# State-space phase: backward half of the masked weights staged in two PSUM banks, with the ScalarE and VectorE waits and the order of the group loop rearranged

A Trainium2 kernel in raw Bass, reviewed for correctness before it was run.

## The reference

~~~python
import math
import jax, jax.numpy as jnp
from jax import lax
import numpy as np
D_MODEL = 1024
BATCH = 1
SEQ = 1024
DEPTH = 2
N_MIXERS = 2
N_A_LAYERS = (DEPTH + 1) // 2
N_B_LAYERS = DEPTH // 2
A_HEADS = 16
A_HEAD_DIM = 64
A_WIDTH = A_HEADS * A_HEAD_DIM
DILATION_PAIRS = ((128, 1), (512, 4), (2048, 16))
N_DIL = len(DILATION_PAIRS)
A_QBLOCK = 128
A_IN_COLS = N_DIL * 3 * A_WIDTH + A_WIDTH
SSM_INNER = 2 * D_MODEL
SSM_HEAD_DIM = 64
SSM_HEADS = SSM_INNER // SSM_HEAD_DIM
SSM_STATE = 128
SSM_GROUPS = 4
SSM_CONV = 5
SSM_CHUNK = 128
SSM_CONV_DIM = SSM_INNER + 2 * SSM_GROUPS * SSM_STATE
SSM_IN_COLS = SSM_INNER + SSM_CONV_DIM + 2 * SSM_HEADS
DEEPNORM_ALPHA = (2 * DEPTH) ** 0.25
DEEPNORM_BETA = (8 * DEPTH) ** -0.25
LN_EPS = 1e-5
RMS_EPS = 1e-5
kernel_name = "hybrid_dilated_attn_ssd_encoder"
def _layer_norm(x, g, b):
    xf = x.astype(jnp.float32)
    mu = jnp.mean(xf, axis=-1, keepdims=True)
    var = jnp.mean(jnp.square(xf - mu), axis=-1, keepdims=True)
    y = (xf - mu) * lax.rsqrt(var + LN_EPS) * g.astype(jnp.float32) + b.astype(jnp.float32)
    return y.astype(x.dtype)
def _rms_norm(x, g):
    xf = x.astype(jnp.float32)
    y = xf * lax.rsqrt(jnp.mean(jnp.square(xf), axis=-1, keepdims=True) + RMS_EPS)
    return (y * g.astype(jnp.float32)).astype(x.dtype)
def _alibi_slopes(n):
    return jnp.asarray(2.0 ** (-8.0 * (np.arange(n, dtype=np.float32) + 1.0) / n), dtype=jnp.float32)
def _dilated_group(q, k, v, window, dil, slopes):
    bsz, s, h, dh = q.shape
    length = s // dil
    radius = window // (2 * dil)
    qb = math.gcd(length, A_QBLOCK)
    nblk = length // qb
    span = qb + 2 * radius
    def to_sub(t):
        return t.reshape(bsz, length, dil, h, dh).transpose(0, 2, 3, 1, 4)
    qs = to_sub(q).reshape(bsz, dil, h, nblk, qb, dh)
    pad = ((0, 0), (0, 0), (0, 0), (radius, radius), (0, 0))
    kp = jnp.pad(to_sub(k), pad)
    vp = jnp.pad(to_sub(v), pad)
    idx = np.arange(nblk)[:, None] * qb + np.arange(span)[None, :]
    kb = kp[:, :, :, idx]
    vb = vp[:, :, :, idx]
    scores = jnp.einsum('bdhnqe,bdhnke->bdhnqk', qs, kb).astype(jnp.float32) / math.sqrt(dh)
    delta = np.arange(span)[None, :] - radius - np.arange(qb)[:, None]
    keypos = np.arange(nblk)[:, None, None] * qb + np.arange(span)[None, None, :] - radius
    valid = (np.abs(delta)[None] <= radius) & (keypos >= 0) & (keypos < length)
    dist = jnp.asarray(np.abs(delta) * dil, dtype=jnp.float32)
    alibi = -slopes[:, None, None] * dist[None]
    scores = jnp.where(valid, scores + alibi[None, None, :, None], -jnp.inf)
    m = jnp.max(scores, axis=-1, keepdims=True)
    p = jnp.exp(scores - m)
    z = jnp.sum(p, axis=-1, keepdims=True)
    o = jnp.einsum('bdhnqk,bdhnke->bdhnqe', p.astype(v.dtype), vb) / z.astype(v.dtype)
    lse = (m + jnp.log(z))[..., 0]
    o = o.reshape(bsz, dil, h, length, dh).transpose(0, 3, 1, 2, 4).reshape(bsz, s, h, dh)
    lse = lse.reshape(bsz, dil, h, length).transpose(0, 3, 1, 2).reshape(bsz, s, h)
    return o, lse
def _dilated_attention_mixer(h, w_in, w_out):
    bsz, s, _ = h.shape
    proj = h @ w_in
    qkv = proj[..., :N_DIL * 3 * A_WIDTH].reshape(bsz, s, N_DIL, 3, A_HEADS, A_HEAD_DIM)
    gate = proj[..., N_DIL * 3 * A_WIDTH:]
    slopes = _alibi_slopes(A_HEADS)
    outs, lses = [], []
    for g, (window, dil) in enumerate(DILATION_PAIRS):
        o, l = _dilated_group(qkv[:, :, g, 0], qkv[:, :, g, 1], qkv[:, :, g, 2], window, dil, slopes)
        outs.append(o)
        lses.append(l)
    wts = jax.nn.softmax(jnp.stack(lses, axis=-1), axis=-1).astype(h.dtype)
    o = jnp.einsum('bshg,bshgd->bshd', wts, jnp.stack(outs, axis=3))
    y = o.reshape(bsz, s, A_WIDTH) * jax.nn.silu(gate)
    return y @ w_out
def _segsum_exp(a_cum):
    t = a_cum.shape[-1]
    mask = np.tril(np.ones((t, t), dtype=bool))
    diff = a_cum[..., :, None] - a_cum[..., None, :]
    return jnp.where(mask, jnp.exp(jnp.where(mask, diff, 0.0)), 0.0)
def _ssd_scan(x, dt, a, bm, cm):
    bsz, s, h, p = x.shape
    g, n = bm.shape[-2:]
    rep = h // g
    nc = s // SSM_CHUNK
    xf = x.astype(jnp.float32)
    xg = (xf * dt[..., None]).reshape(bsz, nc, SSM_CHUNK, g, rep, p)
    bc = bm.astype(jnp.float32).reshape(bsz, nc, SSM_CHUNK, g, n)
    cc = cm.astype(jnp.float32).reshape(bsz, nc, SSM_CHUNK, g, n)
    ac = (dt * a).reshape(bsz, nc, SSM_CHUNK, h).transpose(0, 3, 1, 2)
    a_cum = jnp.cumsum(ac, axis=-1)
    lmat = _segsum_exp(a_cum).reshape(bsz, g, rep, nc, SSM_CHUNK, SSM_CHUNK)
    cb = jnp.einsum('bclgn,bcsgn->bgcls', cc, bc)
    y_diag = jnp.einsum('bgrcls,bcsgrp->bclgrp', cb[:, :, None] * lmat, xg)
    decay_states = jnp.exp(a_cum[..., -1:] - a_cum).reshape(bsz, g, rep, nc, SSM_CHUNK)
    states = jnp.einsum('bcsgn,bgrcs,bcsgrp->bcgrpn', bc, decay_states, xg)
    chunk_decay = jnp.moveaxis(jnp.exp(a_cum[..., -1]).reshape(bsz, g, rep, nc), 3, 0)
    def step(hstate, inp):
        dec, st = inp
        return hstate * dec[..., None, None] + st, hstate
    h0 = jnp.zeros((bsz, g, rep, p, n), jnp.float32)
    _, h_prev = lax.scan(step, h0, (chunk_decay, jnp.moveaxis(states, 1, 0)))
    h_prev = jnp.moveaxis(h_prev, 0, 1)
    out_decay = jnp.exp(a_cum).reshape(bsz, g, rep, nc, SSM_CHUNK)
    y_off = jnp.einsum('bclgn,bcgrpn,bgrcl->bclgrp', cc, h_prev, out_decay)
    return (y_diag + y_off).reshape(bsz, s, h, p)
def _ssd_mixer(h, w_in, conv_w, conv_b, dt_bias, a_log, d_skip, norm_w, w_out):
    bsz, s, _ = h.shape
    proj = h @ w_in
    z = proj[..., :SSM_INNER]
    xbc = proj[..., SSM_INNER:SSM_INNER + SSM_CONV_DIM]
    dt_raw = proj[..., SSM_INNER + SSM_CONV_DIM:].astype(jnp.float32)
    half = SSM_CONV // 2
    xbc = lax.conv_general_dilated(
        xbc, conv_w[:, None, :].astype(xbc.dtype), window_strides=(1,), padding=[(half, half)],
        dimension_numbers=('NWC', 'WIO', 'NWC'), feature_group_count=SSM_CONV_DIM)
    xbc = jax.nn.silu(xbc + conv_b)
    xs = xbc[..., :SSM_INNER].reshape(bsz, s, SSM_HEADS, SSM_HEAD_DIM)
    bm = xbc[..., SSM_INNER:SSM_INNER + SSM_GROUPS * SSM_STATE].reshape(bsz, s, SSM_GROUPS, SSM_STATE)
    cm = xbc[..., SSM_INNER + SSM_GROUPS * SSM_STATE:].reshape(bsz, s, SSM_GROUPS, SSM_STATE)
    dtb = dt_bias.astype(jnp.float32)
    dt_f = jax.nn.softplus(dt_raw[..., :SSM_HEADS] + dtb[0])
    dt_b = jax.nn.softplus(dt_raw[..., SSM_HEADS:] + dtb[1])
    a = -jnp.exp(a_log.astype(jnp.float32))
    y_f = _ssd_scan(xs, dt_f, a[0], bm, cm)
    flip = lambda t: jnp.flip(t, axis=1)
    y_b = flip(_ssd_scan(flip(xs), flip(dt_b), a[1], flip(bm), flip(cm)))
    y = y_f + y_b + d_skip.astype(jnp.float32)[:, None] * xs.astype(jnp.float32)
    y = y.astype(h.dtype).reshape(bsz, s, SSM_INNER) * jax.nn.silu(z)
    y = _rms_norm(y, norm_w)
    return y @ w_out
def setup_inputs(seed: int = 0) -> dict:
    key = jax.random.key(seed)
    ks = jax.random.split(key, 20)
    f32 = jnp.float32
    nrm = lambda k, shape, scale: jax.random.normal(k, shape, f32) * scale
    x = jax.random.normal(ks[0], (BATCH, SEQ, D_MODEL), f32)
    c = jax.random.normal(ks[1], (BATCH, D_MODEL), f32)
    ada_w = nrm(ks[2], (DEPTH, D_MODEL, 3 * D_MODEL), D_MODEL ** -0.5)
    ada_b = nrm(ks[3], (DEPTH, 3 * D_MODEL), 0.02)
    ln_g = 1.0 + nrm(ks[4], (DEPTH, D_MODEL), 0.02)
    ln_b = nrm(ks[5], (DEPTH, D_MODEL), 0.02)
    a_w_in = nrm(ks[6], (N_A_LAYERS, D_MODEL, A_IN_COLS), D_MODEL ** -0.5)
    a_w_out = nrm(ks[7], (N_A_LAYERS, A_WIDTH, D_MODEL), DEEPNORM_BETA * A_WIDTH ** -0.5)
    b_w_in = nrm(ks[8], (N_B_LAYERS, D_MODEL, SSM_IN_COLS), D_MODEL ** -0.5)
    b_conv_w = nrm(ks[9], (N_B_LAYERS, SSM_CONV, SSM_CONV_DIM), SSM_CONV ** -0.5)
    b_conv_b = nrm(ks[10], (N_B_LAYERS, SSM_CONV_DIM), 0.02)
    dt0 = jnp.exp(jax.random.uniform(ks[11], (N_B_LAYERS, 2, SSM_HEADS), f32,
                                     math.log(1e-3), math.log(1e-1)))
    b_dt_bias = dt0 + jnp.log(-jnp.expm1(-dt0))
    b_a_log = jnp.log(jax.random.uniform(ks[12], (N_B_LAYERS, 2, SSM_HEADS), f32, 1.0, 16.0))
    b_d = 1.0 + nrm(ks[13], (N_B_LAYERS, SSM_HEADS), 0.02)
    b_norm_w = 1.0 + nrm(ks[14], (N_B_LAYERS, SSM_INNER), 0.02)
    b_w_out = nrm(ks[15], (N_B_LAYERS, SSM_INNER, D_MODEL), DEEPNORM_BETA * SSM_INNER ** -0.5)
    return {"x": x, "c": c, "ada_w": ada_w, "ada_b": ada_b, "ln_g": ln_g, "ln_b": ln_b,
            "a_w_in": a_w_in, "a_w_out": a_w_out,
            "b_w_in": b_w_in, "b_conv_w": b_conv_w, "b_conv_b": b_conv_b,
            "b_dt_bias": b_dt_bias, "b_a_log": b_a_log, "b_d": b_d,
            "b_norm_w": b_norm_w, "b_w_out": b_w_out}
def reference(x, c, ada_w, ada_b, ln_g, ln_b, a_w_in, a_w_out,
              b_w_in, b_conv_w, b_conv_b, b_dt_bias, b_a_log, b_d, b_norm_w, b_w_out):
    cond = jax.nn.silu(c)
    for i in range(DEPTH):
        mod = cond @ ada_w[i] + ada_b[i]
        shift, scale, gate = jnp.split(mod, 3, axis=-1)
        h = x * (1.0 + scale[:, None, :]) + shift[:, None, :]
        j = i // N_MIXERS
        if i % N_MIXERS == 0:
            y = _dilated_attention_mixer(h, a_w_in[j], a_w_out[j])
        else:
            y = _ssd_mixer(h, b_w_in[j], b_conv_w[j], b_conv_b[j], b_dt_bias[j],
                           b_a_log[j], b_d[j], b_norm_w[j], b_w_out[j])
        x = _layer_norm(DEEPNORM_ALPHA * x + gate[:, None, :] * y, ln_g[i], ln_b[i])
    return x
_drawn_inputs = setup_inputs
def setup_inputs(seed=0):
    import zlib
    import numpy as np
    out = dict(_drawn_inputs(seed))
    spreads = {}
    factors = {'ada_b': 4.64, 'b_conv_b': 8.0, 'b_d': 8.0, 'b_norm_w': 8.0}
    for name, (base, spread) in spreads.items():
        noise = np.random.default_rng([zlib.crc32(name.encode()), seed]).standard_normal(out[name].shape)
        drawn = base * np.exp(spread * noise) if base else spread * noise
        out[name] = __import__('jax').numpy.asarray(drawn.astype(out[name].dtype))
    for name, factor in factors.items():
        out[name] = (out[name] * factor).astype(out[name].dtype)
    return out
~~~

## The kernel before

This version passed the check below.

Parts that the change does not touch are left out, as marked.

~~~python
from contextlib import ExitStack
import concourse.bass as bass
from concourse import mybir
F32 = mybir.dt.float32
F32R = mybir.dt.float32r
ALU = mybir.AluOpType
ACT = mybir.ActivationFunctionType
P = 128
SEQ = 1024
D = 1024
KT = D // P
HALF = 512
DEPTH = 2
ALPHA = (2 * DEPTH) ** 0.25
LN_EPS = 1e-5
RMS_EPS = 1e-5
HEADS, HD = 16, 64
PAIRS = HEADS // 2
DILS = (1, 4, 16)
RADIUS = 64
MASKED = -2.0 ** 100
KC0 = SEQ + 2 * RADIUS
VT2, Q2, K2, VT0, Q0, K0, GATE, VT1, Q1, K1 = range(10)
FIRST_TILES = (VT0, Q0, K0, VT1, Q1, K1)
LAST_TILES = (VT2, Q2, K2, GATE)
TILE_GROUP = {VT2: (2, 2), Q2: (2, 0), K2: (2, 1), VT0: (0, 2), Q0: (0, 0), K0: (0, 1),
              VT1: (1, 2), Q1: (1, 0), K1: (1, 1)}
UNITS = 20
# ... lines 29 to 81 left out
def attention_phase(nc, io, keep):
    with ExitStack() as ctx:
        def sb(name, shape, dt=F32):
            return ctx.enter_context(nc.sbuf_tensor(name, shape, dt))
        def ps(name, shape):
            return ctx.enter_context(nc.psum_tensor(name, shape, F32))
        def sem(name):
            return nc.alloc_semaphore(name)
# ... lines 90 to 94 left out
        with nc.sbuf_tensor("y_last", [P, 2, SEQ], F32R) as y_last:
            pass
        qk2 = sb("qk2", [P, 2, SEQ])
        with nc.sbuf_tensor("a_slot", [P, 2 * SEQ], F32) as a_slot:
# ... lines 99 to 102 left out
        with nc.sbuf_tensor("w_third", [P, KT, P], F32R) as w_third_hi:
            pass
        qT1 = sb("qT1", [P, SEQ])
        with nc.sbuf_tensor("w_third_lo", [P, KT, P], F32R) as w_third_lo:
# ... lines 107 to 126 left out
        AR = 4
        a_ring = [nw[:, 2 * i:2 * i + 2].rearrange("p a c -> p (a c)") for i in range(AR - 1)] + [a_slot[:]]
        QUARTER = 2 * P
# ... lines 130 to 133 left out
        EIGHTH = 3 * D // 8
        n_rows = nw[:, 3:6].rearrange("p a c -> p (a c)").rearrange("p (k c) -> p k c", k=KT)
        n_acc = n_rows[:, 0, :]
        NE = EIGHTH // P
# ... lines 138 to 141 left out
        PAIR_BANKS = [tp[:, i % 2, 4 * (i // 2):4 * (i // 2) + 4] for i in range(KT // 2)]
        FIRST_BANKS = [b[:, i] for b in (pp, sp_, op) for i in range(2)]
# ... lines 144 to 153 left out
        MT = SEQ // P
# ... lines 155 to 189 left out
        DUOS = UNITS // 2
        V_AT = {1: 2, 4: 0, 8: 1}
# ... lines 192 to 202 left out
        T_EVENTS = t_events(V_AT)
        NT = len(T_EVENTS)
        T_AT = {e: n for n, e in enumerate(T_EVENTS)}
        T_LAST = {e: n for n, e in enumerate(t_events({1: 2}, True))}
        T0 = 4
        CZ_IN = 16 * 3
# ... lines 209 to 213 left out
        def programs(block, after):
            @block.sync
            def _(sp):
# ... lines 217 to 313 left out
                sp.dma_start(bcol[:, 1, 2 * KT:3 * KT], io["ada_b"][0, 1, 2 * D:3 * D].rearrange("(k p) -> p k", p=P),
                             allow_slow_non_contiguous=True).then_inc(b_in, 16)
                sp.wait_ge(gate_copied, 1)
                sp.dma_start(io["gate_row"][0:1, :], g_row).then_inc(gate_out, 16)
# ... lines 318 to 424 left out
            def _(pe):
                def project(unit, par, tile, slot, half, part):
                    if part == 0:
                        pe.wait_ge(lo_done, tile + 1)
                        pe.wait_ge(pp_free, unit - 3 if isinstance(unit, int) and unit in (6, 7) else unit + 1)
                    for k in (2 * part, 2 * part + 1):
# ... lines 431 to 534 left out
                def pair_sums(i):
# ... lines 536 to 540 left out
                    last.then_inc(col_full, 1)
                def first_products(tile, k):
                    pe.wait_ge(lo_done, tile + 1)
                    pe.wait_ge(h_lo, k + 1)
                    hi, lo = first_hi[tile], first_lo[tile]
# ... lines 546 to 553 left out
                FIRST_ORDER = (((0, 0), (0, 1), (1, 0)), ((1, 1), (0, 2), (1, 2), (0, 3), (1, 3), (2, 0)),
# ... lines 555 to 575 left out
                FIRST_TILE_AT = {5: (0, 1), 6: (2, 3), 7: (4, 5), 8: (6,)}
# ... lines 577 to 660 left out
            def _(act):
                def split_hi(n, slot, rounds):
# ... lines 663 to 670 left out
                    nc.scalar.activation(dst.rearrange("p k c -> p (k c)"),
                                         w_raw[:, slot].rearrange("p k c -> p (k c)"),
                                         ACT.Copy).then_inc(hi_done, 1)
                def put(dst, src, **kw):
                    return nc.scalar.activation(dst, src, ACT.Copy, **kw)
                def evacuate(j, unit, par, kind, half, scale_col):
# ... lines 677 to 679 left out
                    if kind == GATE:
# ... lines 681 to 687 left out
                        dst = gate[:].rearrange("p (r i) -> p r i", r=16)[:, :, 32 * half:32 * half + 32]
                        put(dst, by_r, scale=0.5).then_inc(pp_free, 1)
                        return
                    g, which = TILE_GROUP[kind]
# ... lines 692 to 727 left out
                def numerators(j, d):
# ... lines 729 to 738 left out
                    else:
                        dst, src = num[:, 2, HALF * (d - 8):HALF * (d - 7)], op[:, d % 2, :]
                    put(dst, src).then_inc(o_free, 1)
                def shares(j):
                    act.wait_ge(cd_ready, j + 1)
                    flat = cz[:, 0].rearrange("p g i -> p (g i)")
                    nc.scalar.activation(flat, flat, ACT.Exp, scale=-1.0).then_inc(ce_ready, 1)
                act.preload_act_table_set("exp_and_others")
                act.sem_inc(pp_free, 2)
                act.sem_inc(o_free, 2)
                act.wait_ge(c_in, 16)
                nc.scalar.activation(cc[:, 1, :], cc[:, 0, :], ACT.Exp, scale=-1.0).then_inc(c_exp, 1)
                split_hi(0, 0, 1)
                def modulated(dst, k):
# ... lines 753 to 800 left out
                STEP_TILES = tuple(range(10))
                first_duo(0, False)
                with act.Fori(0, PAIRS - 1) as j:
# ... lines 804 to 815 left out
                    nc.scalar.activation(qscale[:], qscale[:], ACT.Copy,
                                         scale=2.0).then_inc(scale_set, 1)
                    act.wait_ge(scale_set, j + 1)
                    first_duo(j + 1, True)
                def split_w_out(k):
                    n = W_OUT0 + k
                    act.wait_ge(w_in[n % 2], 16 * (n // 2 + 1))
                    if k == 0:
                        act.wait_ge(pp_full, 20 * PAIRS)
                    put(wo_hi[:, k, :], w_raw[:, n % 2].rearrange("p k c -> p (k c)")).then_inc(hi_done, 1)
                def split_y(m):
                    if m < 2:
# ... lines 828 to 831 left out
                    src = x1[:, m, 0:(PAIRS - 1) * P].rearrange("p (k t) -> p k t", k=PAIRS - 1)
                    put(y_hi[:, m % 2, 0:PAIRS - 1, :], src).then_inc(y_hi_done, 1)
                def split_last(half):
                    act.wait_ge(last_merged, half + 1)
# ... lines 836 to 838 left out
                OUT_SPLITS = {4: (0, 1), 5: (2, 3), 6: (4, 5), 7: (6, 7)}
# ... lines 840 to 867 left out
                for m in range(MT - 1):
# ... lines 869 to 874 left out
                    nc.scalar.activation(x1[:, m], x1[:, m], ACT.Identity, bias=ln_sd[:, m % 2, 3:4],
                                         scale=ln_sd[:, m % 2, 2:3]).then_inc(normed, 1)
                    if m in (1, 3):
                        split_y(6 + m // 2)
# ... lines 879 to 886 left out
            def _(dve):
# ... lines 888 to 988 left out
                def rest_of_h(k):
                    dve.wait_ge(h_made[min(k, 1)], max(k, 1))
                    dve.wait_ge(h_hi, k + 1)
                    nc.vector.tensor_tensor(keep["h_lo0"][:, k, :], h_ring[k % 4],
# ... lines 993 to 1057 left out
                STEPS = 7
# ... lines 1059 to 1169 left out
SSM_INNER = 2 * D
SH = SSM_INNER // HD
NS = 128
GROUPS = 4
GH = SH // GROUPS
TAPS = 5
CH = SEQ // P
XB = 6
# ... lines 1178 to 1192 left out
def state_space_phase(nc, io, keep, first):
    with ExitStack() as ctx:
        def sb(name, shape, dt=F32):
            return ctx.enter_context(nc.sbuf_tensor(name, shape, dt))
        def ps(name, shape):
            return ctx.enter_context(nc.psum_tensor(name, shape, F32))
        def sem(name):
            return nc.alloc_semaphore(f"{name}_s")
        GW = GH * HD
# ... lines 1202 to 1205 left out
        with nc.sbuf_tensor("w_out_lo_z", [P, 4, D], F32R) as w_out_lo_z:
# ... lines 1207 to 1214 left out
        with nc.sbuf_tensor("y_hi_2", [P, 2, KT, P], F32R) as y_hi_2:
            pass
        cbm = sb("cbm", [P, CH, 2, P])
        with nc.sbuf_tensor("w_out_lo_r", [P, 4, D], F32R) as w_out_lo_r:
# ... lines 1219 to 1222 left out
        with nc.sbuf_tensor("y_lo_2", [P, 2, KT, P], F32R) as y_lo_2:
# ... lines 1224 to 1227 left out
        with nc.sbuf_tensor("wd2", [P, 2, GW], F32R) as wd2:
# ... lines 1229 to 1245 left out
        MT = SEQ // P
        KO = 2 * KT
# ... lines 1248 to 1264 left out
        ORDER = [(m, c) for c in range(2) for m in range(3)] + [(m, c) for m in range(3, MT) for c in range(2)]
        AT = {mc: n for n, mc in enumerate(ORDER)}
# ... lines 1267 to 1275 left out
        CG = CH * GH
# ... lines 1277 to 1279 left out
        f_dt, f_in, f_tot = by_dir(2), by_dir(4), by_dir(6)
        def flat(ap):
            return ap.rearrange("p k c -> p (k c)")
        def by_chunk(ap):
            return ap.rearrange("p (c w) -> p c w", c=CH)
        flat_rw = rw[:].rearrange("p a d h t -> p (a d h t)")
        fac_all = flat_rw[:, 0:GROUPS * 8 * CG].rearrange("p (g k) -> p g k", g=GROUPS)
        row_cum = flat_rw[0:W2, 2 * SEQ:3 * SEQ]
        row_exp = flat_rw[0:W2, 3 * SEQ:4 * SEQ]
        raw = flat_rw.rearrange("p (k t) -> p k t", k=KT)
        e, m, ac = by_chunk(flat(vv[:, 0, 4:8, :])), by_chunk(hf[:, 1, :]), by_chunk(hb[:, 1, :])
        cum, tot = by_chunk(us[:, 0, :]), by_chunk(us[:, 1, :])
        dif, dt = by_chunk(ew[:, 0, 0, :]), by_chunk(ew[:, 0, 1, :])
        brow, a_raw = xw[:, 0:W2], xw[:, W2:2 * W2]
        wd, wd_hi, wd_lo = by_chunk(hf[:, 0, :]), by_chunk(wd2[:, 0, :]), by_chunk(wd2[:, 1, :])
        UNIT_AT = [(0, 0), (1, 0), (0, 1), (1, 1)] + [(f, h) for f in range(2, XB) for h in range(2)]
        def bank(u):
            return (pp[:, 0, :], pp[:, 1, :], bt_bank[:], st_p[:])[u] if u < 4 else pp[:, u % 2, :]
        def x_place(n, i):
            if isinstance(n, int) and i % 2:
                return yo_p[:, 0, :], yo_p[:, 1, 0:P]
            return fill[:], bt_p
        def tangents(h, banked):
            return ((fill, bt_bank)[h][:] if banked else th[:, h, :])
        def x_bank(n):
            return (yo_p, pp)[n // 2 % 2][:, n % 2, :] if n < KT else yo_p[:, n % 2, :]
        dt_raw = flat_rw[0:W2, 0:SEQ]
        cum_p, tot_p, dt_p = by_chunk(fill[:]), by_chunk(yd_p[:]), by_chunk(yd_p[:])
        arow, r, lg = yo_p[:, 0, 0:W2], by_chunk(yo_p[:, 1, :]), by_chunk(fill[:])
        names = ("hi_done lo_done pp_full pp_free centre_done tanh_done silu_done "
                 "add_done min_done exp_done wx_done both_done back_done xw_ready st_full h_ready hd_ready "
                 "yo_full yd_full u_done v_done y_added y_set y_gated z_tanh z_done xu_full xu_free "
                 "cb_full cbm_done gconv_done dg_set v_step").split()
        S, START = {}, {}
        for i, n in enumerate(names):
            S[n], START[n] = first["spent"][i] if i < len(first["spent"]) else (sem(n), 2)
        CONSTS = 16 * 7
        const_in, w_in = sem("const_in"), sem("w_in")
        rows_in, ew_in, fac_in = [sem("rows_in0"), sem("rows_in1")], [sem("ew_in0"), sem("ew_in1")], sem("fac_in")
        wd_hi_done, wd_lo_done, raw_full, raw_done = (sem("wd_hi_done"), sem("wd_lo_done"), sem("raw_full"),
                                                      sem("raw_done"))
        hb_out, hb_in = [sem("hb_out0"), sem("hb_out1")], [sem("hb_in0"), sem("hb_in1")]
        y_out = [sem(f"y_out{kt}") for kt in range(4)]
        t_full, h_made, h_hi, h_lo = sem("t_full"), sem("h_made"), sem("h_hi"), sem("h_lo")
        dt_full, neg_abs, exped, logged = sem("dt_full"), sem("neg_abs"), sem("exped"), sem("logged")
        a_done, ac_ready, cum_full, cum_ready = (sem("a_done"), sem("ac_ready"), sem("cum_full"),
                                                 sem("cum_ready"))
        row_full, row_done, row_out = sem("row_full"), sem("row_done"), sem("row_out")
        sums_done, in_exped, fac_made, fac_out = (sem("sums_done"), sem("in_exped"), sem("fac_made"),
# ... lines 1329 to 1342 left out
        LAST = GROUPS - 1
# ... lines 1344 to 1349 left out
        UB = 2 * XB
        NU = 14
        QPS = 6
        UNIT_A = {2: 2, 4: 5, 6: 8}
        UNIT_B = {0: 0, 1: 1, 2: 3, 3: 4, 4: 6, 5: 7, 6: 9, 7: 10}
        SILU = {2: 0, 3: 1, 5: 2, 6: 3, 7: 4}
        SPLIT_EARLY = {0: 1, 4: 4}
        SPLIT_MID = {1: 2, 2: 3, 5: 5, 6: 6}
        SPLIT_TAIL = {0: 7, 2: 8, 4: 9, 6: 10}
        SPLIT_LAST = {0: 1, 2: 2, 4: 3}
# ... lines 1360 to 1405 left out
        def modulate(act, k, half):
# ... lines 1407 to 1410 left out
            nc.scalar.activation(raw[:, k, :], x_bank(n), ACT.Identity, bias=keep["mods"][:, 1, k:k + 1],
                                 scale=keep["mods"][:, 1, KT + k:KT + k + 1]).then_inc(h_made, 1)
        def of_h(name, k, half):
            return keep[name][:, k, half * HALF:(half + 1) * HALF]
# ... lines 1415 to 1430 left out
        def programs(block):
            @block.sync
            def _(sp):
# ... lines 1434 to 1445 left out
                def keep_hb(n, k):
                    wait(sp, "h_ready", NU * n + (k + 1))
                    sp.dma_start(io["hb"][6 - k], hb[:, k % 2, :]).then_inc(hb_out[k % 2], 16)
                for n in range(2, 6):
# ... lines 1450 to 1452 left out
                sp.dma_start(io["gate_row"][1].rearrange("(k p) -> p k", p=P), keep["mods"][:, 1, 2 * KT:3 * KT],
                             allow_slow_non_contiguous=True).then_inc(first["gate_out"], 16)
                sp.wait_ge(row_done, 2)
                sp.dma_start(io["cum_rows"].rearrange("c d g h t -> (d g h) c t"),
# ... lines 1457 to 1489 left out
                def load_o(k):
                    if k == 0:
                        wait(sp, "lo_done", 10 * LAST + XB + 4)
                    elif k == 1:
                        wait(sp, "st_full", NU * LAST + NU)
                    elif k == 2:
                        wait(sp, "yo_full", CH * LAST + CH)
# ... lines 1497 to 1499 left out
                def load_y(n):
# ... lines 1501 to 1504 left out
                    elif n == 1:
                        wait(sp, "yd_full", CH * LAST + CH - 1)
                    else:
                        if n == 3:
# ... lines 1509 to 1601 left out
            def _(pool):
                def silu(f):
# ... lines 1604 to 1607 left out
                    nc.gpsimd.tensor_tensor(stage[:, f, :], stage[:, f, :], t, ALU.add
                                            ).then_inc(S["silu_done"], 2)
                def decayed_inputs(n, k):
                    d, c = (1, 7 - k) if k < 7 else (0, k - 7)
                    wait(pool, "st_full", NU * n + k - paired(n, k))
                    nc.gpsimd.tensor_tensor(per_head(xw_of(n, k)), per_head(x[:, c, :]), bcast(f_in[:, c, d, :], HD),
                                            ALU.mult).then_inc(S["xw_ready"], 1)
                def decay(j, c):
                    wait(pool, "h_ready", NU * j + (7 + c))
                    wait(pool, "yo_full", CH * j + c)
                    nc.gpsimd.tensor_tensor(per_head(hf[:, (c + 1) % 2, :]), per_head(hf[:, c % 2, :]),
                                            bcast(f_tot[:, c, 0, :], HD), ALU.mult).then_inc(S["hd_ready"], 1)
                def weights(j, c):
                    wait(pool, "both_done", CH * j + (c + 1))
                    wait(pool, "exp_done", CH * j + (c + 1))
                    nc.gpsimd.tensor_tensor(flat(vv[:, c % 2]), flat(rw[:, c % 2, 1]), flat(vv[:, c % 2]),
                                            ALU.mult).then_inc(S["wx_done"], 1)
                def add_states(j, c):
                    wait(pool, "v_done", CH * j + (c + 1))
                    for d in (0, 1):
                        if (c, d) in ((0, 0), (CH - 1, 1)):
                            continue
                        wait(pool, "y_added", NU * j + (adds(c) + (d if c else 0)))
                        nc.gpsimd.tensor_tensor(y_cols(c), y_cols(c),
                                                us[:, d, :].rearrange("p (k t) -> p k t", k=4),
# ... lines 1633 to 1709 left out
            def _(pe):
                def project_k(out, slot, half, k):
# ... lines 1712 to 1716 left out
                    return last
                def project(par, tile, slot, half, part):
                    if part == 0:
                        wait(pe, "lo_done", tile + 1)
                    for k in (2 * part, 2 * part + 1):
                        ins = project_k(pp[:, par, :], slot, half, k)
                    return ins
                def state(n, k):
                    d, c = (1, 7 - k) if k < 7 else (0, k - 7)
                    wait(pe, "xw_ready", NU * n + (k + 1))
                    wait(pe, "h_ready", NU * n + k - paired(n, k))
                    nc.tensor.matmul(st_of(n, k), bt[:, c, :], xw_of(n, k), start=True,
                                     stop=True).then_inc(S["st_full"], 1)
                def outputs(j, c):
                    wait(pe, "u_done", CH * j + c)
                    wait(pe, "h_ready", NU * j + (7 + c))
                    if c == 0:
                        wait(pe, "cbm_done", 2 * j + 2)
# ... lines 1735 to 1748 left out
                    for kt in range(4):
                        for half in range(2):
                            h = 2 * kt + half
                            last = nc.tensor.matmul(yd_p[HD * half:HD * half + HD, kt * P:(kt + 1) * P],
                                                    x[:, c, h * HD:(h + 1) * HD], vv[:, c % 2, h, :],
                                                    start=True, stop=True)
                    last.then_inc(S["yd_full"], 1)
                def unstage(n, i):
                    if i == 0:
                        wait(pe, "silu_done", UB * n + 10)
                    if not isinstance(n, int):
                        wait(pe, "xu_free", 8 * n + i)
# ... lines 1761 to 1769 left out
                def products(n, b):
                    if b == 0:
                        wait(pe, "silu_done", UB * n + UB)
                        wait(pe, "u_done", CH * n)
                    for c in range(4 * b, 4 * b + 4):
# ... lines 1775 to 1808 left out
                for u in range(4, UB):
                    wait(pe, "pp_free", u - 3 if u < 6 else u - 1)
                    for part in range(4):
                        project(u % 2, u // 2, u // 2 % 2, u % 2, part)
                        if (u, part) == (6, 1):
# ... lines 1814 to 1817 left out
                            nc.tensor.matmul(yd_p[:], tri[:, 2, :], hb[:, 1, :], start=True,
                                             stop=True).then_inc(cum_full, 1)
                        if (u, part) == (7, 0):
                            pe.wait_ge(cum_ready, 1)
# ... lines 1822 to 1928 left out
            def _(act):
                def put(dst, src, **kw):
                    return nc.scalar.activation(dst, src, ACT.Copy, **kw)
                def centre(unit, xu, f, half, src):
                    wait(act, "pp_full", unit + 1)
                    w = gconv[:, (TAPS + 1) * f:(TAPS + 1) * (f + 1)]
                    mid, b = w[:, 2:3], w[:, TAPS:TAPS + 1]
                    if half == 0:
                        nc.scalar.activation(stage[:, f, HALF:HALF + 2], src[:, 0:2], ACT.Identity, scale=0.0,
                                             bias=b)
                        ins = nc.scalar.activation(stage[:, f, 0:HALF], src, ACT.Identity, scale=mid, bias=b)
                    else:
                        ins = nc.scalar.activation(stage[:, f, HALF + 2:SEQ], src[:, 2:HALF], ACT.Identity,
                                                   scale=mid, bias=b)
                    ins.then_inc(S["centre_done"], 1)
                def tanh(tile, f, banked=False):
                    wait(act, "pp_free", 3 if isinstance(tile, int) and tile == 0 else 2 * tile + 2)
                    wait(act, "silu_done", 2 * tile)
                    for h in range(2):
                        nc.scalar.activation(tangents(h, banked), stage[:, f, h * HALF:(h + 1) * HALF],
                                             ACT.Tanh).then_inc(S["tanh_done"], 1)
                def back(j, c):
                    if c % 4 == 0:
                        wait(act, "cbm_done", 2 * j + (c // 4 + 1))
                    wait(act, "yd_full", CH * j + (c - 1))
                    if c == 1:
                        wait(act, "st_full", NU * j + 7)
                    for h in range(GH):
                        last = put(vv[:, c % 2, h, :], cbm[:, c, 1, :], scale=f_dt[:, c, 1, h:h + 1])
                    last.then_inc(S["back_done"], 1)
                def conv_weights(g):
                    src = conv[:, g, :] if isinstance(g, int) else conv[:, bass.ds(g, 1), :].rearrange(
                        "p a c -> p (a c)")
                    wait(act, "pp_free", UB * g)
                    put(gconv[:], src, scale=0.5).then_inc(S["gconv_done"], 1)
                    wait(act, "gconv_done", g + 1)
                def skip_weights(n):
                    put(dg[:], dcol[:, bass.ds(4 * n, 4)]).then_inc(S["dg_set"], 1)
                def skip(n, kt):
                    wait(act, "dg_set", n + 1)
                    wait(act, "silu_done", UB * n + (2 * kt + 2))
                    if not isinstance(n, int):
                        act.wait_ge(y_out[kt], 32 * n)
                    put(y[:, kt, :], stage[:, kt, :], scale=dg[:, kt:kt + 1]).then_inc(S["y_set"], 1)
                def unstaged(n, i):
                    wait(act, "xu_full", 8 * n + (i + 1))
                    if i == 0:
                        wait(act, "yd_full", CH * n)
                        wait(act, "st_full", NU * n)
                    x_p, b_p = x_place(n, i)
                    put(x[:, 7 - i, :], x_p)
                    put(bt[:, 7 - i, :], b_p).then_inc(S["xu_free"], 1)
                def shift(j, c):
                    act.wait_ge(rows_in[c % 2], 64 * j + 16 * (c // 2 + 1))
# ... lines 1983 to 2005 left out
                put(dt_raw[:, 0:HALF], fill[0:W2, :])
                put(dt_raw[:, HALF:SEQ], yd_p[0:W2, :]).then_inc(raw_done, 1)
                first_centre(2)
                split_hi(act, 2, 0)
# ... lines 2010 to 2033 left out
                for n in range(2):
                    put(row_cum[:, n * HALF:(n + 1) * HALF], yo_p[0:W2, n, :]).then_inc(row_done, 1)
                for n in range(2):
                    nc.scalar.activation(row_exp[:, n * HALF:(n + 1) * HALF], yo_p[0:W2, n, :],
# ... lines 2038 to 2061 left out
                def group(j, last):
                    units = 20 * j + UB
                    def tile(f):
                        return XB * j + (XB + f)
                    def middle(u):
# ... lines 2067 to 2071 left out
                    def silu_half(u):
# ... lines 2073 to 2075 left out
                        nc.scalar.activation(th[:, u % 2, :], pp[:, u % 2, :], ACT.Tanh,
                                             scale=0.5).then_inc(S["z_tanh"], 1)
                    if last:
                        wait(act, "y_gated", 8 * j + 8 - 8)
# ... lines 2080 to 2082 left out
                            if c >= 1:
                                silu_half(c - 1)
                            if c + 1 < CH:
                                shift(j, c + 1)
                                back(j, c + 1)
                                if c == 6:
                                    split_y(0)
                                exponentials(j, c + 1)
                            if c == 6:
                                split_o(0)
                                split_o(1)
                                split_y(1)
                        silu_half(7)
                        return
                    conv_weights(j + 1)
                    for c in range(CH):
                        if c in UNIT_A:
                            middle(UNIT_A[c])
                        if c in SPLIT_EARLY:
                            split(SPLIT_EARLY[c])
                        if c == 2:
                            wait(act, "y_gated", 8 * j)
                        if c + 1 < CH:
                            shift(j, c + 1)
                            back(j, c + 1)
                        middle(UNIT_B[c])
                        if c in SPLIT_MID:
                            split(SPLIT_MID[c])
                        if c in SILU:
                            tanh(tile(SILU[c]), SILU[c], True)
                        if c + 1 < CH:
                            exponentials(j, c + 1)
                    skip_weights(j + 1)
                    for i in range(8):
                        if i == 0:
                            middle(11)
                        if i in SPLIT_TAIL:
                            split(SPLIT_TAIL[i])
                        unstaged(j + 1, i)
                        if i == 0:
                            tanh(tile(5), 5)
                            wait(act, "silu_done", UB * j + 2 * UB)
                        wait(act, "pp_full", units + UB + (i + 1))
                        if i >= 2:
                            wait(act, "y_gated", 8 * j + (i - 1))
                        nc.scalar.activation(th[:, i % 2, :], pp[:, i % 2, :], ACT.Tanh,
                                             scale=0.5).then_inc(S["z_tanh"], 1)
                        if i in (3, 5, 7):
                            skip(j + 1, i // 2 - 1)
                        if i == 5:
                            act.wait_ge(fac_in, 16 * j + 32)
                            shift(j + 1, 0)
                        if i == 7:
                            back(j + 1, 0)
                            exponentials(j + 1, 0)
                    skip(j + 1, 3)
                def split_o(k):
# ... lines 2140 to 2144 left out
                    elif k == KT:
                        wait(act, "yd_full", CH * LAST + CH)
                    elif k == KT + 4:
                        for kt in range(4):
                            act.wait_ge(y_out[kt], 32 * LAST + 16)
                        act.wait_ge(half_out, 64)
                    put(wo_hi(k), o_raw[k % 3], scale=nw[:, k:k + 1]).then_inc(o_hi_done, 1)
                def split_y(n):
                    act.wait_ge(y_in[n % 2], 16 * (n // 2 + 1))
                    if n in (0, 2):
                        wait(act, "pp_full", 20 * LAST + UB + (6 + n))
                    elif n < 4:
                        wait(act, "both_done", CH * LAST + (4, CH)[n // 2])
                    else:
                        act.wait_ge(part_done, n - 3)
                    put(y_hi[n % 4], y_raw(n)).then_inc(y_hi_done, 1)
                def square(n):
                    if n == 0:
# ... lines 2163 to 2166 left out
                SQ_READ = [n + 1 if c == 0 else m + 1 for n, (m, c) in enumerate(ORDER)]
# ... lines 2168 to 2184 left out
                        for n in (4, 5):
                            split_y(n)
                        for n in (4, 5):
                            square(n)
                for n in range(6, 8):
                    split_y(n)
                    square(n)
                for m in range(MT):
                    act.wait_ge(ms_ready, m + 1)
                    nc.scalar.activation(rms[:, 1:2], rms[:, 0:1], ACT.Sqrt).then_inc(rms_root, 1)
                    act.wait_ge(var_ready, m + 1)
                    nc.scalar.activation(ln_sd[:, 1:2], ln_sd[:, 0:1], ACT.Sqrt).then_inc(root_done, 1)
                    if m >= 1 and 2 * m + 7 < 2 * MT:
                        for n in range(2 * m + 6, 2 * m + 8):
                            split_y(n)
                            square(n)
            @block.vector
            def _(dve):
                def lesser(j, c):
                    wait(dve, "add_done", CH * j + (c + 1))
                    nc.vector.tensor_tensor(rw[:, c % 2, 1], rw[:, c % 2, 0], rw[:, c % 2, 1],
                                            ALU.min).then_inc(S["min_done"], 1)
                def both(j, c):
                    wait(dve, "back_done", CH * j + (c + 1))
                    for h in range(GH):
                        v = vv[:, c % 2, h, :]
                        last = nc.vector.scalar_tensor_tensor(v, cbm[:, c, 0, :], f_dt[:, c, 0, h:h + 1], v, ALU.mult,
                                                              ALU.add)
                    last.then_inc(S["both_done"], 1)
                def update(n, k):
                    c = 7 - k if k < 7 else k - 7
                    wait(dve, "st_full", NU * n + (k + 1))
                    dst, came = hb[:, k % 2, :] if k < 7 else hf[:, (c + 1) % 2, :], st_of(n, k)
                    if 2 <= k < 7:
                        dve.wait_ge(hb_out[k % 2], (32 if k % 2 else 48) * n + 16 * (k // 2))
                    if k in (0, 7):
                        nc.vector.tensor_copy(dst, came).then_inc(S["h_ready"], 1)
                        return
                    if k > 7:
                        wait(dve, "hd_ready", 6 * n + (k - 7))
                        nc.vector.tensor_tensor(dst, dst, came, ALU.add).then_inc(S["h_ready"], 1)
                        return
                    wait(dve, "h_ready", NU * n + k)
                    src = hb[:, (k - 1) % 2, :]
                    for h in range(GH):
                        cols = slice(h * HD, (h + 1) * HD)
                        last = nc.vector.scalar_tensor_tensor(dst[:, cols], src[:, cols], f_tot[:, c, 1, h:h + 1],
                                                              came[:, cols], ALU.mult, ALU.add)
                    last.then_inc(S["h_ready"], 1)
                def assemble(j, c):
                    d0, d1 = (1 if c == 0 else 0), (1 if c == CH - 1 else 2)
                    wait(dve, "yo_full", CH * j + (c + 1))
                    wait(dve, "y_added", NU * j + adds(c))
                    dve.wait_ge(ew_in[c % 2], 128 * j + 32 * (c // 2 + 1))
                    nc.vector.tensor_tensor(us[:, d0:d1], yo_p[:, d0:d1], ew[:, c % 2, d0:d1],
                                            ALU.mult).then_inc(S["u_done"], 1)
                    wait(dve, "yd_full", CH * j + (c + 1))
                    if c == 0:
                        wait(dve, "y_set", 4 * j + 4)
# ... lines 2244 to 2254 left out
                def convolve(ch, xu, f, half, src=None, beside=None):
# ... lines 2256 to 2264 left out
                    for k in (0, 1, 3, 4):
# ... lines 2266 to 2274 left out
                        if beside:
                            beside()
                def silu(tile, f, banked=False):
                    for h in range(2):
                        wait(dve, "tanh_done", 2 * tile + (h + 1))
                        part = stage[:, f, h * HALF:(h + 1) * HALF]
                        nc.vector.scalar_tensor_tensor(part, tangents(h, banked), 1.0, part, ALU.add,
                                                       ALU.mult).then_inc(S["silu_done"], 1)
                dc = Chain(dve, d_step, 0)
                W = [P, CH, W2]
                def decays_a():
                    dve.wait_ge(dt_full, 1)
                    dc.link(nc.vector.tensor_tensor(dt_p, dt_p, brow.unsqueeze(1).broadcast_to(W), ALU.add))
                    dc.link(nc.vector.tensor_scalar(e, dt_p, -1.0, None, ALU.mult))
                    nc.vector.tensor_tensor(e, dt_p, e, ALU.min).then_inc(neg_abs, 1)
                def decays_b():
                    dve.wait_ge(exped, 1)
# ... lines 2292 to 2364 left out
                STEPS = 7 * XB + 8
                def group(j, last):
                    ch = Chain(dve, S["v_step"], START["v_step"] + steps0 + STEPS * j)
                    def tile(f):
                        return XB * j + (XB + f)
                    def silu_z(u):
# ... lines 2371 to 2403 left out
                    if last:
                        silu_z(7)
                        wait(dve, "z_done", 8)
                        wait(dve, "y_added", NU * j + NU)
                        for i in range(8):
                            kt, half = i % 4, i // 4
# ... lines 2410 to 2420 left out
                    silu(tile(5), 5)
                    wait(dve, "y_added", NU * j + NU)
                    for i in range(8):
                        if i:
# ... lines 2425 to 2502 left out
def build(nc, io, out):
    def scratch(name, shape):
        return nc.dram_tensor(name, shape, F32, kind="Internal").ap()
# ... lines 2506 to 2514 left out
    with ExitStack() as ctx:
        def held(name, shape, dt=F32, scope=ctx):
            return scope.enter_context(nc.sbuf_tensor(name, shape, dt))
# ... lines 2518 to 2520 left out
        with nc.sbuf_tensor("w_out_hi", [P, KT, D], F32R) as w_out_hi:
# ... lines 2522 to 2537 left out
def kernel(**inputs):
# ... lines 2539 to 2543 left out
    def given(name, a):
        a = _np.ascontiguousarray(a)
        arrays[f"in_{name}"] = a
        io[name] = nc.dram_tensor(f"in_{name}", a.shape, F32, kind="ExternalInput").ap()
# ... lines 2548 to 2578 left out
    given("sel", _np.tile(_np.eye(2 * GH, dtype=_np.float32), (2, 1)))
# ... lines 2580 to 2583 left out
    given("slope", _np.tile(slope[None, :], (P, 1)).astype(_np.float32))
    given("qscale", _np.concatenate([1 / (8 * rows), 2 / (8 * rows)], 1).astype(_np.float32))
    out = nc.dram_tensor("out", (SEQ // P, P, D), F32, kind="ExternalOutput").ap()
# ... lines 2587 to 2590 left out
~~~

## The change

The backward term that ScalarE prepares for each chunk moves out of `vv` into the PSUM banks `fill` and `bt_bank`, four heads per bank. VectorE's `both` reads it there and becomes the first writer of `vv`. `back` therefore no longer waits for TensorE to release `vv`; that wait moves into `both`. The banked tangents use the same two banks, so the two users take turns through `both_done` and `silu_done`, and `exponentials` is issued before the tanh so that it is not held up.

~~~diff
--- before.py
+++ after.py
@@ -1300,8 +1300,10 @@
                 return yo_p[:, 0, :], yo_p[:, 1, 0:P]
             return fill[:], bt_p
         def tangents(h, banked):
             return ((fill, bt_bank)[h][:] if banked else th[:, h, :])
+        def back_part(h):
+            return (fill, bt_bank)[h // 4][:, h % 4 * P:(h % 4 + 1) * P]
         def x_bank(n):
             return (yo_p, pp)[n // 2 % 2][:, n % 2, :] if n < KT else yo_p[:, n % 2, :]
         dt_raw = flat_rw[0:W2, 0:SEQ]
         cum_p, tot_p, dt_p = by_chunk(fill[:]), by_chunk(yd_p[:]), by_chunk(yd_p[:])
@@ -1949,13 +1951,11 @@
                                              ACT.Tanh).then_inc(S["tanh_done"], 1)
                 def back(j, c):
                     if c % 4 == 0:
                         wait(act, "cbm_done", 2 * j + (c // 4 + 1))
-                    wait(act, "yd_full", CH * j + (c - 1))
-                    if c == 1:
-                        wait(act, "st_full", NU * j + 7)
+                    wait(act, "both_done", CH * j + c)
                     for h in range(GH):
-                        last = put(vv[:, c % 2, h, :], cbm[:, c, 1, :], scale=f_dt[:, c, 1, h:h + 1])
+                        last = put(back_part(h), cbm[:, c, 1, :], scale=f_dt[:, c, 1, h:h + 1])
                     last.then_inc(S["back_done"], 1)
                 def conv_weights(g):
                     src = conv[:, g, :] if isinstance(g, int) else conv[:, bass.ds(g, 1), :].rearrange(
                         "p a c -> p (a c)")
@@ -2103,16 +2103,19 @@
                         if c == 2:
                             wait(act, "y_gated", 8 * j)
                         if c + 1 < CH:
                             shift(j, c + 1)
+                            if c - 1 in SILU:
+                                wait(act, "silu_done", 2 * tile(SILU[c - 1]) + 2)
                             back(j, c + 1)
                         middle(UNIT_B[c])
                         if c in SPLIT_MID:
                             split(SPLIT_MID[c])
-                        if c in SILU:
-                            tanh(tile(SILU[c]), SILU[c], True)
                         if c + 1 < CH:
                             exponentials(j, c + 1)
+                        if c in SILU:
+                            wait(act, "both_done", CH * j + min(c + 2, CH))
+                            tanh(tile(SILU[c]), SILU[c], True)
                     skip_weights(j + 1)
                     for i in range(8):
                         if i == 0:
                             middle(11)
@@ -2205,12 +2208,14 @@
                     nc.vector.tensor_tensor(rw[:, c % 2, 1], rw[:, c % 2, 0], rw[:, c % 2, 1],
                                             ALU.min).then_inc(S["min_done"], 1)
                 def both(j, c):
                     wait(dve, "back_done", CH * j + (c + 1))
+                    wait(dve, "yd_full", CH * j + (c - 1))
+                    if c == 1:
+                        wait(dve, "st_full", NU * j + 7)
                     for h in range(GH):
-                        v = vv[:, c % 2, h, :]
-                        last = nc.vector.scalar_tensor_tensor(v, cbm[:, c, 0, :], f_dt[:, c, 0, h:h + 1], v, ALU.mult,
-                                                              ALU.add)
+                        last = nc.vector.scalar_tensor_tensor(vv[:, c % 2, h, :], cbm[:, c, 0, :],
+                                                              f_dt[:, c, 0, h:h + 1], back_part(h), ALU.mult, ALU.add)
                     last.then_inc(S["both_done"], 1)
                 def update(n, k):
                     c = 7 - k if k < 7 else k - 7
                     wait(dve, "st_full", NU * n + (k + 1))
~~~

## The check

The check is the build for the chip, then a run in the instruction-level simulator with its race detector on. The run must end, and the outputs must be finite and agree with the reference within bounds. The ways it can end:

A. it passes
B. a data race: two accesses to the same memory (SBUF, PSUM or DRAM) that nothing orders, a PSUM bank conflict among them
C. a semaphore race: a wait that different increments can meet, or an increment or clear that is not ordered with a wait and can change what the wait sees
D. deadlock or hang: instructions wait on each other for ever, whether the build finds the cycle, the simulator stops, or the run times out
E. NaN or inf turns up in an output or on the way
F. wrong values: finite, but they differ from the reference by more than the check allows
G. a read of memory that was never written or still holds another tile's data, or an access out of bounds
H. the build refuses the kernel: no space, an operand or instruction that the hardware rules do not allow, or a check of the builder such as low-precision accumulation
I. the chip stops the program with an error

## The review, before the run

The riskiest resource is the bank pair `fill`/`bt_bank`. It now has three users in a group: `back`→`both`, banked `tanh`→`silu`, and TensorE `unstage`→ACT `unstaged`.

**back → both → back.** `both` waits `back_done` CH*j+c+1. The next `back(j, c)` waits `both_done` CH*j+c, meaning chunks 0..c-1 have been read. A single copy of the banks is therefore safe.

**back → tanh.** SILU has trips 2, 3, 5, 6 and 7.
- Before tanh, ACT waits `CH * j + min(c + 2, CH)`: 4, 5, 7, 8, 8.
- The latest `back` issued by then is chunk 3, 4, 6, 7, 7, so every count is exact.

**tanh → back.** `back(c+1)` waits `2 * tile(SILU[c - 1]) + 2` at c = 3, 4 and 6, which covers tiles 0, 1 and 2. Tile 3 (c=6) is followed only by tile 4's tanh, which waits `silu_done` at `2 * tile`. Closed.

**tanh → unstage → back(j+1, 0).**
- TensorE waits `silu_done` UB*n+10, five tiles, before it writes `fill`. Tile 4's tanh already followed `both_done` 8.
- `back(j + 1, 0)` comes at i==7, after `unstaged(j + 1, 7)` has read the banks on the same in-order engine and after its `xu_full` wait.
- The rest of `bt_bank` was last read by tile 4's silu, which ACT knows is complete.

**vv.**
- The old ACT waits are now on VectorE: `yd_full` CH*j+(c-1), which is the diagonal of chunk c-2 with the same parity.
- For c==1 there is also `st_full` NU*j+7. The count is unchanged and the first writer now waits it.
- Pool's in-place `weights` still follows `both_done`, and TensorE still reads after Pool.

**Lost transitive knowledge on ACT.** `back(7)` used to know `yd_full` 6 and now knows 5 through `both(6)`. The later ACT writers shown wait explicitly: `unstaged` on `yd_full`, `split_y` on `pp_full`, `both_done` or `part_done`, and `split_o(KT)` on `yd_full`. `shift` waits `rows_in`. Nothing visible leans on the old wait.

**Deadlock.**
- VectorE's `both` already waited for `yd_full` and `st_full` through `back_done`, so those edges are not new.
- The new edges require VectorE to issue `both(c+1)`, then `silu(SILU[c])`, then `both(c+2)`, with `lesser(c+1)` ahead of that silu because `exponentials` now precedes tanh.
- The VectorE group loop is not shown. ACT issues shift, back, middle, tanh in trip c, and a VectorE loop mirroring that satisfies the requirement. The clip `min(c + 2, CH)` also fits `both(c+1)` in trip c.
- If `both(c+1)` sat after the silu, ACT and VectorE would stop at c=2 of the first group. This place deserves the least trust.

**Other possible users of the two banks.**
- The second state bank behind `st_of`/`paired` is not shown. In the tail `pp` holds z, `fill`/`bt_bank` hold unstaging, and the `u_done` wait in `products` points at `yo_p`. That leaves `yd_p` as the natural partner.
- In the last group an output projection could use the banks early. If TensorE issues it after the chunk 7 diagonal, `both_done` → Pool → TensorE orders it.

**Prologue.** `back(0, 0)` has a trivial `both_done` wait. It needs `cbm_done`, hence the products, and should follow ACT's own unstaging.

**Operand rules.** ACT writes fp32 into PSUM. `both` has one PSUM tensor input, `back_part(h)`; `cbm` and the scalar are in SBUF. The PSUM page of the Trainium skill allows one PSUM tensor input per VectorE instruction and 4-byte writes to PSUM. `h % 4 * P` gives four disjoint 128-column slices, and both banks are 512 wide, as `tangents` uses them.

**Uninitialised reads and numerics.** All eight slices are written before `back_done`. The arithmetic is the same product and sum. Exp and tanh share a table set, and the reorder changes no value.

Chances: A 0.65, B 0.12, C 0.02, D 0.14, E 0.01, F 0.03, G 0.01, H 0.02, I 0.00.

Forecast: A

## The result

The version failed with a data race.

~~~text
RaceCondition: Single-core race (core 0)
WRITE(fill) without proper synchronization with prior op READ(fill) which is Activation instruction #1180, but this WRITE is only synchronized with Activation instructions through #1178.
Prior Instruction I-9250 : ACT Activation wait:S[gate_full]>=R[Activation_tmp_9247] out=[dt.float32@trunk_set:[[8192, 128], [1, 512]]] in=[dt.float32@fill_set:[[512, 128], [1, 512]], 0, 1, 0] func=ActivationFunctionType.Copy 
Current Instruction I-9273 : ACT Activation wait:S[num_used]>=R[Activation_tmp_9270] out=[dt.float32@fill_set:[[512, 128], [1, 128]]] in=[dt.float32@cbm_set+128:[[2048, 128], [1, 128]], 0, dt.float32@fac_set+136:[[512, 128], [1, 1]], 0] func=ActivationFunctionType.Copy 
~~~

## The repair

A later version passed the same check. Against the failing version:

~~~diff
--- before.py
+++ after.py
@@ -1947,18 +1947,20 @@
                     wait(act, "pp_free", 3 if isinstance(tile, int) and tile == 0 else 2 * tile + 2)
                     wait(act, "silu_done", 2 * tile)
                     for h in range(2):
                         nc.scalar.activation(tangents(h, banked), stage[:, f, h * HALF:(h + 1) * HALF],
                                              ACT.Tanh).then_inc(S["tanh_done"], 1)
                 def back(j, c):
                     if c % 4 == 0:
                         wait(act, "cbm_done", 2 * j + (c // 4 + 1))
                     wait(act, "both_done", CH * j + c)
+                    if c == 0:
+                        wait(act, "xu_free", 8 * j + 8)
                     for h in range(GH):
                         last = put(back_part(h), cbm[:, c, 1, :], scale=f_dt[:, c, 1, h:h + 1])
                     last.then_inc(S["back_done"], 1)
                 def conv_weights(g):
                     src = conv[:, g, :] if isinstance(g, int) else conv[:, bass.ds(g, 1), :].rearrange(
                         "p a c -> p (a c)")
                     wait(act, "pp_free", UB * g)
                     put(gconv[:], src, scale=0.5).then_inc(S["gconv_done"], 1)
                     wait(act, "gconv_done", g + 1)
~~~

## Why

The race is inside ScalarE. `unstaged` reads `fill`, and a few instructions later `back`, also on ScalarE, writes it with no wait on that read's completion.

**What the message names.** The current instruction writes columns 0 to 127 of `fill` from `cbm_set+128`. That is `put(back_part(h), cbm[:, c, 1, :], ...)` with h = 0 and c = 0, since one chunk of `cbm` spans 256 elements and index 1 adds 128.

The prior instruction copies all 512 columns of `fill` into `trunk_set`. Among the lines shown, that fits only `put(x[:, 7 - i, :], x_p)` in `unstaged`. Its wait value sits in a register, which fits a call with a loop value. For such a call `x_place` returns `fill[:]` for odd i too.

**The trip.** In the tail loop of `group`, trip i = 7 runs `unstaged(j + 1, 7)`, the z tanh, `skip(j + 1, 2)`, then `back(j + 1, 0)`. From the last x copy, the ScalarE instructions are:
- the x copy of i = 7
- the bt copy of i = 7, which carries the `xu_free` increment
- the tanh
- the skip copy
- the first `back` write

Going backwards from the x copy come the tanh of i = 6 and the bt copy of i = 6. If the x copy is #1180, the tanh is #1179 and that bt copy is #1178.

**Why #1178.** TensorE's `unstage(n, 7)` executes `wait(pe, "xu_free", 8 * n + i)`, that is 8n+7. That proves the bt copy of i = 6 complete. ScalarE learns this through `wait(act, "xu_full", 8 * n + (i + 1))` at 8n+8. This stands in front of the read of i = 7, so it cannot prove that read complete.

The later waits shown do not fill the gap:
- `y_gated` at 8j+6 concerns the z units up to i = 5.
- `cbm_done` follows `products`, whose shown waits are on `silu_done` and `u_done`, not `xu_free`.
- `both_done` at CH*(j+1) proves that VectorE finished reading the previous group's halves. It says nothing of ScalarE's own copies.

ScalarE's proven knowledge therefore stops at #1178, as the message says.

**Why it is new.** Before the change `back` wrote `vv`, which `unstaged` does not touch. Moving the output to `back_part(h)` put a ScalarE write into a bank that ScalarE had just read. `bt_bank` is exposed likewise, provided `bt_p` is a slice of it as the name suggests; its definition is left out.

**The repair.** The lines that remove the race are `if c == 0:` and `wait(act, "xu_free", 8 * j + 8)`. `unstaged` increments `xu_free` eight times per group, so groups 0 to j give 8(j+1) = 8j+8, reached only by the bt copy of i = 7. The x copy precedes that copy on the same engine, and the passing run shows that the checker accepts this as proof for both. Only c = 0 needs it, because later chunks of the group come after that wait. The wait adds a real order and changes no data flow. It is the whole repair; every other line of the change stands.

**Not settled.** The report shows one race only. Why `back(0, 0)` in the prologue was not reported depends on lines left out. The semaphore names `gate_full` and `num_used` appear to be ones taken over from the first phase through `first["spent"]`; the mapping is not shown. The instruction numbering above is counted from the code and agrees with the message, but the trace itself is not printed.

## On a chip

Harm looks unlikely, though nothing shown measures it. The ScalarE page of the Trainium skill gives an overlap of about 93 ns between back-to-back ACTIVATEs, while here three ScalarE instructions, two of them over 512 and 1024 columns, stand between the read and the write. The stale results that the skill measures between two instructions of one engine with no semaphore are reads after writes, not a write after a read, so that the checker alone objects is an inference from the code and that figure.

## The review in hindsight

The step that went wrong is: "`back(j + 1, 0)` comes at i==7, after `unstaged(j + 1, 7)` has read the banks on the same in-order engine and after its `xu_full` wait." It found the right pair of instructions and then took issue order on ScalarE as proof that the read was complete. The `xu_full` wait was offered as support, but it precedes the read of i = 7 and carries `xu_free` only up to 8n+7.

The code shows places where the kernel does not rely on issue order. `conv_weights` writes `gconv` on ScalarE and at once executes `wait(act, "gconv_done", g + 1)`. `skip` waits `dg_set` for ScalarE's own write, and the first phase waits `scale_set` the same way. Those are reads after writes, but they pointed to the question of which wait proves the last `unstaged` copy complete. Looking for `xu_free` at 8n+8 ahead of `back` would have found none.

The counts for `both_done`, `silu_done` and `yd_full` hold. The order in VectorE's loop, named as the least trusted place, did not stop the repaired version, which differs only by the added wait.

## What to carry to other kernels

When a buffer moves to a place that the same engine also reads or writes, list the pairs within that engine as well as those between engines, and name the wait that proves the earlier access complete. Here the race detector did not accept issue order on ScalarE alone as that proof. A wait placed before an access cannot show that the access has ended; count whether the semaphore reaches the increment of the last access, not the one before it.
